# A change to a kernel

A Trainium2 kernel in raw Bass. Each change is traced through the code before it is run; then its result is given, and at the end why.

## The inputs

From the reference program:

~~~python
D_MODEL = 1024
BATCH = 1
SEQ = 512
DEPTH = 2
DEC_BATCH = 8
DEC_SEQ = 4
PAST_LEN = 2048
PAGE_SIZE = 128
HEAD_DIM = 64
D_A = D_MODEL // 2
D_B = D_MODEL // 2
N_HEADS_B = D_B // HEAD_DIM
CONV_A = 3
D_C = D_MODEL
CONV_C = 31
D_FF = ((8 * D_MODEL // 3 + 127) // 128) * 128
CONV_FFN = 3
Q_BLOCK = 128
N_EVEN = (DEPTH + 1) // 2
N_ODD = DEPTH // 2
EPS = 1e-6
D_IN0 = 3 * D_A + 3 * D_B + N_HEADS_B
kernel_name = 'hybrid_shortconv_fox_conformer_convffn_step'
_drawn_inputs = setup_inputs
def setup_inputs(seed: int = 0) -> dict:
    key = jax.random.key(seed)
    ks = jax.random.split(key, 32)
    n_pages = PAST_LEN // PAGE_SIZE
    n_used = DEC_BATCH * n_pages
    n_pool = n_used + n_used // 4
    def nrm(k, shape, scale):
        return jax.random.normal(k, shape, jnp.float32) * scale
    return {
        'x_prompt': nrm(ks[0], (BATCH, SEQ, D_MODEL), 1.0),
        'x_sample': nrm(ks[1], (DEC_BATCH, DEC_SEQ, D_MODEL), 1.0),
        'cache_k': nrm(ks[2], (N_EVEN, n_pool, PAGE_SIZE, N_HEADS_B, HEAD_DIM), 1.0),
        'cache_v': nrm(ks[3], (N_EVEN, n_pool, PAGE_SIZE, N_HEADS_B, HEAD_DIM), 1.0),
        'cache_logf': jax.nn.log_sigmoid(3.0 + nrm(ks[4], (N_EVEN, n_pool, PAGE_SIZE, N_HEADS_B), 1.0)),
        'page_table': jax.random.permutation(ks[5], n_pool)[:n_used].reshape(DEC_BATCH, n_pages).astype(jnp.int32),
        'state_conv_a': nrm(ks[6], (N_EVEN, DEC_BATCH, CONV_A - 1, D_A), 1.0),
        'state_conv_c': nrm(ks[7], (N_ODD, DEC_BATCH, CONV_C - 1, D_C), 1.0),
        'state_ffn': nrm(ks[8], (DEPTH, DEC_BATCH, CONV_FFN - 1, D_FF), 1.0),
        'norm_mix0': 1.0 + nrm(ks[9], (N_EVEN, D_MODEL), 0.02),
        'w_in0': nrm(ks[10], (N_EVEN, D_MODEL, D_IN0), D_MODEL ** -0.5),
        'b_forget': 3.0 + nrm(ks[11], (N_EVEN, N_HEADS_B), 0.1),
        'conv_a_w': nrm(ks[12], (N_EVEN, CONV_A, D_A), CONV_A ** -0.5),
        'q_norm': 1.0 + nrm(ks[13], (N_EVEN, HEAD_DIM), 0.02),
        'k_norm': 1.0 + nrm(ks[14], (N_EVEN, HEAD_DIM), 0.02),
        'w_out0': nrm(ks[15], (N_EVEN, D_A + D_B, D_MODEL), (D_A + D_B) ** -0.5),
        'norm_mix1': 1.0 + nrm(ks[16], (N_ODD, D_MODEL), 0.02),
        'w_pw1': nrm(ks[17], (N_ODD, D_MODEL, 2 * D_C), D_MODEL ** -0.5),
        'b_pw1': nrm(ks[18], (N_ODD, 2 * D_C), 0.02),
        'conv_c_w': nrm(ks[19], (N_ODD, CONV_C, D_C), CONV_C ** -0.5),
        'conv_c_b': nrm(ks[20], (N_ODD, D_C), 0.02),
        'ln_c_g': 1.0 + nrm(ks[21], (N_ODD, D_C), 0.02),
        'ln_c_b': nrm(ks[22], (N_ODD, D_C), 0.02),
        'w_pw2': nrm(ks[23], (N_ODD, D_C, D_MODEL), D_C ** -0.5),
        'norm_ffn': 1.0 + nrm(ks[24], (DEPTH, D_MODEL), 0.02),
        'w_up': nrm(ks[25], (DEPTH, D_MODEL, 2 * D_FF), D_MODEL ** -0.5),
        'conv_ffn_w': nrm(ks[26], (DEPTH, CONV_FFN, D_FF), CONV_FFN ** -0.5),
        'w_down': nrm(ks[27], (DEPTH, D_FF, D_MODEL), D_FF ** -0.5),
    }
def setup_inputs(seed=0):
    import zlib
    import numpy as np
    out = dict(_drawn_inputs(seed))
    spreads = {}
    factors = {'q_norm': 8.0,
     'k_norm': 2.933,
     'b_pw1': 2.722,
     'conv_c_b': 3.29,
     'ln_c_g': 5.359,
     'ln_c_b': 6.418}
    for name, (base, spread) in spreads.items():
        noise = np.random.default_rng([zlib.crc32(name.encode()), seed]).standard_normal(out[name].shape)
        drawn = base * np.exp(spread * noise) if base else spread * noise
        out[name] = __import__('jax').numpy.asarray(drawn.astype(out[name].dtype))
    for name, factor in factors.items():
        out[name] = (out[name] * factor).astype(out[name].dtype)
    return out
~~~

## The kernel

This version passes the check below. Parts that the changes do not touch are left out, as marked.

~~~python
from contextlib import ExitStack, contextmanager
import concourse.bass as bass
from concourse import mybir
F32 = mybir.dt.float32
F32R = mybir.dt.float32r
I32 = mybir.dt.int32
ALU = mybir.AluOpType
ACT = mybir.ActivationFunctionType
AX = mybir.AxisListType
ds = bass.ds
P = 128
D = 1024
DC = D // P
TP = 512
NB, NT = 8, 4
TS = NB * NT
T = TP + TS
HT = T // 2
NH, HD = 8, 64
PG = 16
NPOOL = 160
DFF = 2816
FC = DFF // P
HALF = (12, 10)
CA, CF, CC = 3, 3, 31
# ... lines 26 to 32 stand in the diff
FT = 2 + 2 * NB
class Steps:
    def __init__(self):
        self.base, self.local, self.i, self.per = 0, 0, None, 0
    def tick(self):
        self.local += 1
        return self.now()
# ... lines 40 to 43 left out
    def loop(self, eng, start, end, per):
        self.base += self.local - start * per
        self.local = 0
        with eng.Fori(start, end) as i:
            self.i, self.per = i, per
            yield i
        assert self.local == per, (self.local, per)
        self.base += end * per
        self.local, self.i, self.per = 0, None, 0
# ... lines 53 to 57 left out
        self.slab1 = slab0 + self.slabs
# ... lines 59 to 64 left out
def plan():
    phases, slab = {}, 0
    groups = {False: 0, True: DC}
    rows = [("qkv", 3, DC, 1), ("gates", 3, DC, 1), ("out", 2, DC, 1)]
# ... lines 69 to 76 left out
def param_rows():
    at, rows = 0, {}
# ... lines 79 to 81 left out
        rows[name] = (at, n)
# ... lines 83 to 91 left out
def build(nc, a, o):
    ph = plan()
    order = list(ph.values())
    prow, n_rows = param_rows()
    with ExitStack() as ctx:
        sem = lambda name: ctx.enter_context(nc.semaphore(name))
        top = [SCRATCH]
        def place(name, shape, dt, at=None):
            size = 4
            for n in shape[1:]:
                size *= n
            if at is None:
                at = top[0]
                top[0] += (size + 31) // 32 * 32
            assert at + size <= 229344, name
            return nc.alloc_sbuf_tensor_at(name, shape, dt, offset=at), at
        CH = T * 4
        x, _ = place("x", [P, DC, T], F32)
        xa_h, xa_at = place("xa_h", [P, DC, T], F32R)
        xa_l, _ = place("xa_l", [P, DC, T], F32R)
        h_h, hh_at = place("h_h", [P, HALF[0], T], F32R)
        h_l, hl_at = place("h_l", [P, HALF[0], T], F32R)
        w_raw, raw_at = place("w_raw", [P, SLOTS, DC * P], F32)
        w_h, wh_at = place("w_h", [P, SLOTS, DC * P], F32R)
        w_l, wl_at = place("w_l", [P, SLOTS, DC * P], F32R)
        ident, _ = place("ident", [P, P], F32)
        ones, _ = place("ones", [P, P], F32)
        head_ones, _ = place("head_ones", [P, P], F32)
        causal, _ = place("causal", [P, P], F32)
        later, _ = place("later", [P, P], F32)
        params, _ = place("params", [P, n_rows], F32)
        r_all, _ = place("r_all", [P, T], F32)
        ssum, ss_at = place("ssum", [P, T], F32)
        sq, sq_at = place("sq", [P, 2, T], F32)
        tmp, tmp_at = place("tmp", [P, 2, T], F32)
        base = top[0]
# ... lines 128 to 140 stand in the diff
        fw_h, _ = place("fw_h", [P, DC, NH], F32R)
        fw_l, _ = place("fw_l", [P, DC, NH], F32R)
        ext_a, _ = place("ext_a", [P, 4, NB, CA - 1 + NT], F32)
# ... lines 144 to 157 stand in the diff
        lf_k, _ = place("lf_k", [P, NH * NB, PG], F32, kt_at + 4096)
        suf, _ = place("suf", [P, NH * NB, PG], F32, vt_at)
        pgix, _ = place("pgix", [P, 1], I32, vt_at + 4096)
        fz, _ = place("fz", [NH, T], F32, kt_at)
        fe, _ = place("fe", [NH, T], F32, kt_at + CH)
        seg, _ = place("seg", [NH, T], F32, kt_at + 2 * CH)
        cmask, _ = place("cmask", [NH, 2, TP], F32, kt_at)
        logf, _ = place("logf", [NH, T], F32, vt_at)
        cum, _ = place("cum", [NH, T], F32, vt_at + CH)
        cnm, _ = place("cnm", [NH, NH, TS], F32, vt_at + 2 * CH)
        k_row, _ = place("k_row", [P, 2, 4 * P], F32, hh_at + 8 * CH)
        s_row, _ = place("s_row", [TS, 2, 4 * P], F32, hh_at + 8 * CH + 4096)
        a_row, _ = place("a_row", [2 * NB, 4 * P], F32, sc_at)
        a_out, _ = place("a_out", [FT, 4 * P], F32, sc_at)
        sb, _ = place("sb", [P, 4, TP], F32, hl_at + 8 * CH)
        pt, _ = place("pt", [P, 2, TP], F32, ss_at)
        q_s, _ = place("q_s", [P, TP], F32, ss_at + 4096)
        k_s, _ = place("k_s", [P, TP], F32, ss_at + 6144)
        v_s, _ = place("v_s", [P, 4, P], F32, ss_at + 8192)
        top[0] = base
        gate, _ = place("gate", [P, 2, T], F32)
        cv, _ = place("cv", [P, 2, T], F32)
        sl, _ = place("sl", [P, 2, T], F32)
        sr, sr_at = place("sr", [P, 2, T], F32)
        ext_f, _ = place("ext_f", [P, FC, NB, CF - 1 + NT], F32)
        tail_f, _ = place("tail_f", [P, FC, FT], F32)
        f_row, fr_at = place("f_row", [FT, DFF], F32)
        yc, yc_at = place("yc", [P, DC, T], F32)
        y_row, _ = place("y_row", [P, 2, D], F32, yc_at)
        ua, _ = place("ua", [P, 2, T], F32, base)
        u, _ = place("u", [P, 2, T], F32, base + 2 * CH)
        sg, _ = place("sg", [P, 2, T], F32, base + 4 * CH)
        prod, _ = place("prod", [P, TS, CC], F32, sr_at)
        ext_c, _ = place("ext_c", [P, DC, NB, CC - 1 + NT], F32, hh_at + 8 * CH)
        c_row, _ = place("c_row", [4 * (CC - 1), 2, D], F32, hl_at + 8 * CH)
        tail_c, _ = place("tail_c", [P, DC, UT], F32, fr_at)
        u_row, _ = place("u_row", [UT, D], F32, fr_at + 4096)
        pair = [nc.alloc_psum_tensor(f"pair{n}", [P, 2, 512], F32) for n in range(2)]
        psum_s = nc.alloc_psum_tensor("psum_s", [P, 2, 512], F32)
        bank = [nc.alloc_psum_tensor(f"bank{n}", [P, 512], F32) for n in range(2)]
        pb = [pair[0][:, 0, :], pair[0][:, 1, :], pair[1][:, 0, :], pair[1][:, 1, :]]
        s_raw = [sem(f"raw{j}") for j in range(SLOTS)]
        s_hi, s_lo = sem("hi"), sem("lo")
        s_slab = sem("slab")
        s_free = sem("free")
        s_prm, s_xld, s_st, s_fw, s_ix, s_lf = (sem(n) for n in (
            "params_in", "x_in", "state_in", "fw_in", "index_in", "logf_in"))
        s_cst = sem("constants")
        s_tp = sem("x_turned")
        s_xnew = sem("x_new")
        s_sq, s_ss, s_stat = sem("squares"), sem("added"), sem("sums")
        s_xhi, s_xlo = sem("xa_high"), sem("xa_low")
        s_var, s_rt, s_r = sem("variance"), sem("root"), sem("inv_root")
        s_dve = sem("dve_step")
        s_ya, s_cv, s_sl, s_sr, s_hhi, s_hlo = (sem(n) for n in (
            "y_a", "conv", "silu", "silu_r", "h_high", "h_low"))
        s_out, s_rowdma, s_aout = sem("written"), sem("row_written"), sem("a_written")
        s_misc, s_miscd = sem("short"), sem("short_read")
        s_suf, s_fz, s_fe, s_cum, s_cm, s_cbp, s_cb = (sem(n) for n in (
# ... lines 217 to 223 stand in the diff
        s_sm, s_p, s_lp, s_l = (sem(n) for n in ("shifted", "exps", "exps_added", "exps_summed"))
        s_pvp, s_oev, s_rec = sem("page_valued"), sem("values_read"), sem("inv_sum")
        s_qd = sem("q_side_by_side")
        s_qs, s_s, s_sb, s_pe = (sem(n) for n in ("pair_copied", "p_scored", "p_biased", "p_exp"))
        s_sbr, s_pn, s_ptt, s_ptc, s_po, s_pod = (sem(n) for n in (
            "p_read", "p_norm", "p_turned", "p_tcopied", "p_valued", "p_out"))
        s_rows, s_rowsd = sem("rows_turned"), sem("rows_read")
        s_fst, s_fstd = sem("state_turned"), sem("state_read")
        s_sig, s_u, s_ux, s_mu, s_xc, s_ty, s_s32 = (sem(n) for n in (
# ... lines 233 to 236 left out
        par = lambda name, k: params[:, ds(k + prow[name][0], 1)]
        R = {}
# ... lines 239 to 265 left out
                if tiles is None or phase is ph["gates"]:
# ... lines 267 to 269 left out
        def _(sp):
# ... lines 271 to 304 left out
            sp.dma_start(pgix[:, :], a["page_table"].rearrange("b (p a) -> (b p) a", a=1)).then_inc(s_ix, 16)
# ... lines 306 to 308 left out
            with sp.Fori(1, 3) as i:
                for j in range(4):
                    load(ph["qkv"], i, j, cols(w_in, i * 512 + (1536 + j * P)))
            for i, at in enumerate((512, 1024, 0)):
                for j in range(4):
                    load(ph["gates"], i, j, cols(w_in, at + j * P))
            for j in range(4):
# ... lines 316 to 323 stand in the diff
                place_, arrived = ((k_pg, s_k) if cache == "cache_k" else (v_pg, s_v))
                if not first:
# ... lines 326 to 332 stand in the diff
                sp.wait_ge(s_rowsd, R["kv"] + 2 * t + 1)
                out(o["p_k"][0, 0, t * P:(t + 1) * P].rearrange("t h d -> t (h d)"), k_row[:, t % 2, :], s_rowdma)
                sp.wait_ge(s_rowsd, R["kv"] + 2 * t + 2)
                out(o["p_v"][0, 0, t * P:(t + 1) * P].rearrange("t h d -> t (h d)"), v_tok[:, t, :])
            sp.wait_ge(s_rowsd, R["kv"] + 10)
            out(o["s_k"][0].rearrange("b t h d -> (b t) (h d)"), s_row[:, 0, :])
            out(o["s_v"][0].rearrange("b t h d -> (b t) (h d)"), s_row[:, 1, :])
            sp.wait_ge(s_miscd, 9)
            with nc.allow_non_contiguous_dma(reason="32-byte rows of log forgets"):
                out(o["p_logf"][0, 0].rearrange("(t p) h -> p t h", p=P), lf_row[:, 0:4, :])
# ... lines 343 to 365 stand in the diff
                up, down = a["w_up"][l], a["w_down"][l]
                sp.wait_ge(s_xhi, 8 * NORM["out" if l == 0 else "pw2"] + 1)
                sp.wait_ge(s_out, 16 * n_out[0])
                sp.dma_start(f_row[0:2 * NB, :], a["state_ffn"][l].rearrange("b t d -> (b t) d")).then_inc(s_st, 16)
                for half in range(2):
                    pu, pd, k0 = ph[f"up{l}{half}"], ph[f"down{l}{half}"], half * HALF[0]
# ... lines 372 to 383 left out
            sp.wait_ge(s_slab, ph["down01"].slab1)
# ... lines 385 to 409 left out
        def _(pool):
# ... lines 411 to 423 left out
            g.affine_select(out=ident[:, :], in_=ident[:, :], compare_op=ALU.not_equal, fill=1.0, base=0,
                            pattern=[[-1, P]], channel_multiplier=1).then_inc(s_cst, 1)
            g.affine_select(out=causal[:, :], in_=causal[:, :], compare_op=ALU.is_ge, fill=MASKED, base=0,
                            pattern=[[-1, P]], channel_multiplier=1).then_inc(s_cst, 1)
            g.affine_select(out=later[:, :], in_=later[:, :], compare_op=ALU.is_gt, fill=0.0, base=0,
                            pattern=[[-1, P]], channel_multiplier=1).then_inc(s_cst, 1)
            g.affine_select(out=nbias[:, :, :, :], in_=nbias[:, :, :, :], compare_op=ALU.is_ge, fill=MASKED, base=0,
                            pattern=[[-NT, NB], [0, NH], [0, NT]], channel_multiplier=1).then_inc(s_cst, 1)
            pool.wait_ge(s_cst, 14)
            g.affine_select(out=nbias[:, :, :, :], in_=nbias[:, :, :, :], compare_op=ALU.is_ge, fill=MASKED, base=0,
                            pattern=[[NT, NB], [0, NH], [1, NT]], channel_multiplier=-1).then_inc(s_cst, 1)
# ... lines 435 to 439 left out
            g.tensor_tensor(fw_l[:, :, :], fw[:, :, :], fw_h[:, :, :].bitcast(F32), ALU.subtract).then_inc(s_fw, 1)
            def split_low(turn, slot, tiles):
                n = tiles * P
                pool.wait_ge(s_hi, turn * 4 + (slot + 1))
                g.tensor_tensor(w_l[:, slot, 0:n], w_raw[:, slot, 0:n], w_h[:, slot, 0:n].bitcast(F32),
                                ALU.subtract).then_inc(s_lo, 1)
            for slot in range(3):
                split_low(0, slot, DC)
            for phase in (ph["qkv"], ph["gates"]):
                def turn(i, last, phase=phase):
# ... lines 450 to 455 stand in the diff
                for j in range(4):
                    ahead(split_low, ph["out"], i, j, last)
            turns(pool, ph["out"], turn)
            def ffn(l):
                for half in range(2):
                    pu, pd = ph[f"up{l}{half}"], ph[f"down{l}{half}"]
# ... lines 462 to 484 left out
        def _(act):
            A = nc.scalar.activation
# ... lines 487 to 524 left out
            for i in range(3):
                for j in range(4):
                    ahead(split_high, ph["gates"], i, j, i == 2)
                    c = 4 * i + j
                    if c < 8:
# ... lines 530 to 532 left out
                        A(sq[:, c % 2, :], qkv[:, c, :], ACT.Square).then_inc(s_qsq, 1)
                        act.wait_ge(s_hv, c + 1)
                        A(tmp[:, c % 2, :], tmp[:, c % 2, :], ACT.Sqrt).then_inc(s_hrt, 1)
                    else:
                        m = c - 8
                        act.wait_ge(s_ya, m + 1)
                        A(h_h[:, m, :], g4[:, m, :], ACT.Copy).then_inc(s_hhi, 1)
            for h in range(NH):
                act.wait_ge(s_cbp, h + 1)
                A(cb[:, h, :], bank[(h + 1) % 2][:, :], ACT.Copy).then_inc(s_cb, 1)
            for t in range(5):
                for kv in range(2):
# ... lines 545 to 554 left out
                    A(dst, bank[kv][0:n, :], ACT.Copy).then_inc(s_rowsd, 1)
            act.wait_ge(s_qk, 8)
            act.wait_ge(s_rowsd, R["kv"] + 10)
# ... lines 558 to 564 stand in the diff
                    n = (w + 1) * P
                    act.wait_ge(s_ptt, b * 4 + (w + 1))
                    if not (isinstance(b, int) and b * 4 + w < 2):
                        act.wait_ge(s_po, b * 4 + (w - 1))
                    A(pt[:, w % 2, 0:n], pb[3][:, 0:n], ACT.Copy).then_inc(s_ptc, 1)
# ... lines 570 to 579 stand in the diff
                    if bb == 0 and p == 1:
                        A(v_s[:, :, :], v_tok[:, :, ds(i * P, P)], ACT.Copy).then_inc(s_qs, 1)
                    if p % 4 == 2:
# ... lines 583 to 587 left out
                    if p == 6 and not (isinstance(b, int) and b == 0):
                        batch_exps(b - 1, 1 - bb)
                turned_p(3)
            batch(0, 0)
            batch(0, 1)
# ... lines 593 to 603 stand in the diff
                split_high(ph["out"].slab0 // 4, slot, DC)
            def residual(phase, stage):
                def turn(i, last):
                    for j in range(4):
                        ahead(split_high, phase, i, j, last)
# ... lines 609 to 613 left out
            def rows_of(n, parts, group, dst):
                act.wait_ge(s_rows, group + 1)
                A(dst, bank[(group) % 2][0:parts, 0:n], ACT.Copy).then_inc(s_rowsd, 1)
            def ffn(l):
                root(SQ["out" if l == 0 else "pw2"])
                for half in range(2):
                    pu, pd = ph[f"up{l}{half}"], ph[f"down{l}{half}"]
                    def turn(i, last):
                        for j in range(4):
# ... lines 623 to 625 left out
                            if j % 2 == 0:
# ... lines 627 to 629 left out
                                A(sl[:, b, :], cv[:, b, :], ACT.Silu).then_inc(s_sl, 1)
# ... lines 631 to 677 left out
        def _(dve):
# ... lines 679 to 843 left out
            def bias(b, w):
                n = (w + 1) * P
                dve.wait_ge(s_s, b * 4 + (w + 1))
                V.scalar_tensor_tensor(sb[:, w, 0:n], pb[2][:, 0:n], small[:, ds(b + (160 + w * NH), 1)],
                                       flat(cb[:, ds(b, 1), 0:n]), ALU.add, ALU.subtract).then_inc(s_sbr, 1)
                dve.wait_ge(s_sbr, b * 4 + (w + 1))
                V.tensor_tensor(sb[:, w, n - P:n], sb[:, w, n - P:n], causal[:, :], ALU.add).then_inc(s_dve, 1)
                st.tick()
                after()
                V.tensor_reduce(rmax[:, w:w + 1], sb[:, w, 0:n], AX.X, ALU.max, negate=True).then_inc(s_sb, 1)
            def norm(b, w):
                n = (w + 1) * P
                dve.wait_ge(s_pe, b * 4 + (w + 1))
                V.reciprocal(rinv[:, w:w + 1], rsum[:, w:w + 1]).then_inc(s_dve, 1)
                st.tick()
                after()
                V.tensor_scalar(sb[:, w, 0:n], sb[:, w, 0:n], rinv[:, w:w + 1], None, ALU.mult).then_inc(s_pn, 1)
            wide = lambda ap, n: ap.unsqueeze(1).to_broadcast([P, n, 32])
            def logits(b):
                dve.wait_ge(s_sc, b + 1)
                V.tensor_tensor(sc[:, 0:PG, :].rearrange("p g (h q) -> p (g h) q", q=NT),
                                psum_s[:, 0, :].rearrange("p (g q) -> p g q", q=NT),
                                dk[:, ds(b, 1), :, :].rearrange("p b g h -> p (b g h)").unsqueeze(2)
                                .to_broadcast([P, PG * NH, NT]), ALU.add).then_inc(s_dve, 1)
                st.tick()
                V.tensor_tensor(sc[0:TS, PG, :], bank[1][0:TS, 256:288],
                                nbias[:, ds(b, 1), :, :].rearrange("p b h q -> p (b h q)"), ALU.add).then_inc(s_sev, 1)
                dve.wait_ge(s_sev, b + 1)
                after()
                V.tensor_tensor(sc[:, :, :].rearrange("p g (h q) -> p g h q", q=NT),
                                sc[:, :, :].rearrange("p g (h q) -> p g h q", q=NT),
                                cn_all[:, :, ds(b, 1), :].rearrange("p h b t -> p (h b) t").unsqueeze(1)
                                .to_broadcast([P, PG + 1, NH, NT]), ALU.add).then_inc(s_dve, 1)
                st.tick()
                after()
                V.tensor_reduce(m1, sc[:, :, :].rearrange("p g x -> p x g"), AX.X, ALU.max).then_inc(s_m1, 1)
            def biggest(b):
                dve.wait_ge(s_mt, b + 1)
                V.tensor_reduce(gmax, bank[1][0:32, 0:P], AX.X, ALU.max).then_inc(s_dve, 1)
                st.tick()
                after()
                V.tensor_scalar(diag, ident[0:32, 0:32], gmax, None, ALU.mult).then_inc(s_dg, 1)
            def shift(b):
                dve.wait_ge(s_mb, b + 1)
                V.tensor_tensor(sc[:, :, :], sc[:, :, :], wide(bank[1][:, P:P + 32], PG + 1), ALU.subtract)\
# ... lines 889 to 938 stand in the diff
            biggest(NB - 1)
            shift(NB - 1)
# ... lines 941 to 947 stand in the diff
                V.tensor_tensor(h_l[:, 4 + c, :], qkv[:, c, :], h_h[:, 4 + c, :].bitcast(F32), ALU.subtract)\
                 .then_inc(s_hlo, 1)
            def residual(phase, stage):
# ... lines 951 to 953 left out
                with dve.Fori(0, phase.turns) as i:
                    for q in range(per_turn):
                        m = i * per_turn + q
                        dve.wait_ge(s_slab, phase.slab(i, (q + 1) * phase.per_group - 1) + 1)
                        V.tensor_tensor(halves(flat(x[:, ds(m, 1), :])), gview(q % 2), halves(flat(x[:, ds(m, 1), :])),
                                        ALU.add).then_inc(s_xnew, 1)
# ... lines 960 to 963 left out
            def ffn(l):
                dve.wait_ge(s_fst, 1 + 5 * l)
                V.tensor_copy(ext_f[:, :, :, 0:CF - 1].rearrange("p c b t -> p c b t"),
                              bank[0][:, 0:FC * 2 * NB].rearrange("p (c b t) -> p c b t", c=FC, b=NB)).then_inc(s_fstd, 1)
# ... lines 968 to 1097 left out
        def _(pe):
# ... lines 1099 to 1174 left out
            for t in range(DC):
                for n, (w, v) in enumerate(((fw_h, xa_h), (fw_h, xa_l), (fw_l, xa_h))):
                    for half in range(2):
                        ins = mm(psum_s[0:NH, half, 0:HT], w[:, t, :], v[:, t, half * HT:(half + 1) * HT],
# ... lines 1179 to 1181 left out
            for i in range(3):
                for j in range(4):
                    slab(p, i, j, xa)
                    c = 4 * i + j
                    if c < 8:
# ... lines 1187 to 1191 left out
                        for half in range(2):
                            ins = mm(psum_s[:, half, 0:HT], head_ones[:, :], sq[:, c % 2, half * HT:(half + 1) * HT],
# ... lines 1194 to 1209 left out
            for c in range(4):
                ins = tr(bank[0][0:FT, c * P:(c + 1) * P], tail_a[:, c, :], ident[:, :])
            ins.then_inc(s_misc, 1)
            for h in range(NH):
# ... lines 1214 to 1217 left out
                mm(bank[(h + 1) % 2][:, :], ones[0:NH, :], cmask[:, h % 2, :], start=True, stop=True).then_inc(s_cbp, 1)
            pe.wait_ge(s_qk, 8)
            pe.wait_ge(s_cb, NH)
            for t in range(5):
                for kv in range(2):
# ... lines 1223 to 1225 left out
                    for c in range(4):
                        ins = tr(bank[kv][0:n, c * P:(c + 1) * P], qkv[:, 4 + 4 * kv + c, t * P:t * P + n], ident[:, :])
                    ins.then_inc(s_rows, 1)
            pe.wait_ge(s_rowsd, R["kv"] + 10)
            pe.wait_ge(s_free, ph["gates"].group1)
            def p_score(b, bb, w):
                n = (w + 1) * P
                rows = slice(HD * bb, HD * bb + HD)
                mm(pb[2][:, 0:n], q_s[rows, w * P:(w + 1) * P], k_s[rows, 0:n], start=True, stop=True).then_inc(s_s, 1)
            def p_turn(b, w):
                pe.wait_ge(s_pn, b * 4 + (w + 1))
                for kb in range(w + 1):
                    ins = tr(pb[3][:, kb * P:(kb + 1) * P], sb[:, w, kb * P:(kb + 1) * P], ident[:, :])
                ins.then_inc(s_ptt, 1)
            def p_value(b, bb, w):
                pe.wait_ge(s_ptc, b * 4 + (w + 1))
                rows = slice(HD * bb, HD * bb + HD)
                for kb in range(w + 1):
# ... lines 1244 to 1260 stand in the diff
                tr(bank[1][0:32, 0:P], m1, ident[:, :]).then_inc(s_mt, 1)
            def max_spread(b):
                pe.wait_ge(s_dg, b + 1)
# ... lines 1264 to 1282 stand in the diff
                before = not (known and b == 0)
                for p in range(PG):
                    if before and p == 2:
                        max_turn(b - 1)
                    if before and p == 4:
                        max_spread(b - 1)
                    if before and p == 8:
                        exp_sums(b - 1)
                    turn_page(b, p)
# ... lines 1292 to 1300 stand in the diff
                        score_page(b, p - 1)
                    if p % 4 == 0 and p:
                        if p == 4 and bb == 0:
                            pe.wait_ge(s_qs, i * 3 + 3)
                            if not known:
                                pe.wait_ge(s_pod, i)
                        p_value(b, bb, p // 4 - 1)
                    if p % 4 == 1:
                        if p == 1 and bb == 0:
                            pe.wait_ge(s_qs, i * 3 + 2)
                        p_score(b, bb, p // 4)
                    if p % 4 == 3:
                        p_turn(b, p // 4)
                score_page(b, PG - 1)
                for c in range(4):
                    ins = mm(bank[1][0:TS, 256 + c * 8:256 + c * 8 + 8], qkv[:, 4 + c, TP:T],
                             q_diag[:, c, ds(b, 1), :].rearrange("p a x -> p (a x)"), start=True, stop=True)
                ins.then_inc(s_sc, 1)
                p_value(b, bb, 3)
            batch(0, 0)
            batch(0, 1)
            with pe.Fori(1, NB // 2) as i:
# ... lines 1323 to 1325 left out
            for p in range(4):
                value_page(NB - 2, 0, 8 + p)
            max_spread(NB - 1)
# ... lines 1329 to 1337 stand in the diff
                    if k not in seen:
                        seen.add(k)
                        ready(k)
# ... lines 1341 to 1352 left out
            low_ready = lambda base: lambda k: pe.wait_ge(s_hlo, base + k + 1)
            xa_ready = lambda n: lambda k: pe.wait_ge(s_xlo, 8 * n + k + 1)
            gemm(ph["out"], hid, low_ready(HB["out"]))
            def rows_out(group, src, parts, n, busy):
                if busy:
                    pe.wait_ge(s_rowsd, group - 1)
                for c in range(n):
                    ins = tr(bank[group % 2][0:parts, c * P:(c + 1) * P], src(c), ident[:, :])
                ins.then_inc(s_rows, 1)
            def ffn(l):
                pe.wait_ge(s_st, 16 * (2 if l == 0 else 5))
                for c in range(FC):
                    ins = tr(bank[0][:, c * 2 * NB:(c + 1) * 2 * NB], f_row[0:2 * NB, c * P:(c + 1) * P],
# ... lines 1366 to 1377 left out
            for q in range(4):
                if q >= 2:
                    pe.wait_ge(s_fstd, 1 + q - 1)
                for c in range(2):
                    for k in range(2):
                        ins = tr(bank[q % 2][:, c * 240 + k * 120:c * 240 + k * 120 + 120],
# ... lines 1384 to 1430 left out
~~~

## The check

Each version is built for the chip and then run in the instruction-level simulator with its race detector on. The run must end, and the outputs must be finite and agree with the reference within bounds. A version can fail by a data race, a semaphore race, a deadlock, NaN or inf, wrong values, a read of memory that it has not written, or a refusal by the build. The simulator fills memory that was never written with NaN and refuses most reads of bytes that still belong to an earlier tile. The race detector takes semaphore waits and drains, with what follows from them, as order. Queue order serves between TensorE's matmuls and transposes, except in the row-tile case below; on another engine it does not order a compute instruction's write after an earlier compute instruction's read, whatever the distance. It also counts as data races, when nothing orders them, two engines on one PSUM bank and 32-partition quadrant, reads included; two matmuls from different row tiles of one tiling mode into one bank and quadrant; and two Pool instructions in which different Q7 cores both read or both write the same 16 partitions, the cores being counted from each operand's start partition. A wait on an engine's compute instruction covers its earlier compute instructions. Most reads of SBUF or PSUM bytes last written under another tensor's name are refused, padding included.

## Change 1, to the kernel above

~~~diff
--- before.py
+++ after.py
@@ -26,7 +26,7 @@
 EPS = 1e-6
 MASKED = -1e30
 SLOTS = 4
-KS = 8
+KS, VS = 8, 8
 SCRATCH = 1024
 NQ = T - TP
 UT = (CC - 1) + TS
@@ -128,13 +128,21 @@
         x_rows, _ = place("x_rows", [P, 5, D], F32, hh_at)
         p_rows, _ = place("p_rows", [P, 4, P], F32, hh_at + 5 * D * 4)
         qkv, _ = place("qkv", [P, 12, T], F32)
-        kt, kt_at = place("kt", [P, 4, 4 * P], F32)
+        kt_h, kt_at = place("kt_h", [P, 2, 4 * P], F32R)
+        kt_l, _ = place("kt_l", [P, 2, 4 * P], F32R)
         v_tok, vt_at = place("v_tok", [P, 4, 4 * P], F32)
         sc, sc_at = place("sc", [P, PG + 1, 32], F32)
-        pr, _ = place("pr", [P, 2, PG + 1, 32], F32, hh_at + 4 * CH)
+        pr, _ = place("pr", [P, PG + 1, 32], F32, hl_at + 4 * CH)
+        pr_h, _ = place("pr_h", [P, 2, PG + 1, 32], F32R, hh_at + 4 * CH)
+        pr_l, _ = place("pr_l", [P, 2, PG + 1, 32], F32R, hh_at + 6 * CH)
+        vn_h, _ = place("vn_h", [TS, 4 * P], F32R, hl_at + 5 * CH)
+        vn_l, _ = place("vn_l", [TS, 4 * P], F32R, hl_at + 5 * CH + 2048)
+        own, _ = place("own", [TS, 4 * P], F32, hl_at + 5 * CH + 4096)
         dk, _ = place("dk", [P, NB, PG, NH], F32)
         cn_all, _ = place("cn_all", [P, NH, NB, NT], F32)
         q_diag, _ = place("q_diag", [P, 4, NB, 8], F32)
+        qd_h, _ = place("qd_h", [P, 4, NB, 8], F32R)
+        qd_l, _ = place("qd_l", [P, 4, NB, 8], F32R)
         nbias, _ = place("nbias", [TS, NB, NH, NT], F32)
         small, _ = place("small", [P, 224], F32)
         fw, _ = place("fw", [P, DC, NH], F32)
@@ -144,14 +152,18 @@
         tail_a, _ = place("tail_a", [P, 4, FT], F32)
         lf_row, _ = place("lf_row", [P, 5, NH], F32)
         m1, gmax, diag = small[:, 0:32], small[0:32, 32:33], small[0:32, 64:96]
-        p_sum, rec = small[:, 96:128], small[:, 128:160]
+        p_sum, rec = small[:, 96:128], small[0:TS, 128:129]
+        pick = small[0:TS, 132:136]
         cq = small[:, 160:192]
         cns = small[0:TS, 192:200]
         b_f = small[0:NH, 200:201]
         rmax, rsum, rinv = small[:, 204:208], small[:, 208:212], small[:, 212:216]
         k_pg, _ = place("k_pg", [P, KS, 4 * P], F32, xa_at)
         cb, _ = place("cb", [P, NH, TP], F32, xa_at + KS * 2048)
-        v_pg, _ = place("v_pg", [P, PG, 4 * P], F32, wh_at)
+        v_pg, _ = place("v_pg", [P, VS, 4 * P], F32, wh_at)
+        blocks, _ = place("blocks", [TS, 4 * P], F32, xa_at + KS * 2048 + NH * 2048)
+        v_h, _ = place("v_h", [P, 4, 4 * P], F32R, wl_at)
+        v_l, _ = place("v_l", [P, 4, 4 * P], F32R, wl_at + 4 * 2048)
         u4, _ = place("u4", [P, 4, T], F32, hh_at + 8 * CH)
         g4, _ = place("g4", [P, 4, T], F32, hl_at + 8 * CH)
         lf_pg, _ = place("lf_pg", [P, D], F32, kt_at)
@@ -217,7 +229,11 @@
             "later_pages", "forget_in", "forget_ln", "cum", "c_masked", "c_spread", "c_copied"))
         s_qsq, s_hv, s_hrt, s_qk, s_tail = (sem(n) for n in ("qk_squares", "qk_var", "qk_root", "qk_normed", "tail"))
         s_k = [sem(f"k{n}") for n in range(KS)]
-        s_v = [sem(f"v{n}") for n in range(PG)]
+        s_v = [sem(f"v{n}") for n in range(VS)]
+        s_vh, s_vl, s_vn = sem("v_high"), sem("v_low"), sem("new_v")
+        s_kl, s_ph, s_pl = sem("page_low"), sem("exps_high"), sem("exps_low")
+        s_ow, s_owr = sem("picked"), sem("picked_read")
+        s_pick, s_blk = sem("pick"), sem("blocks")
         s_tr, s_kt, s_sp, s_sc, s_sev = (sem(n) for n in (
             "page_turned", "page_copied", "page_scored", "batch_scored", "scores_read"))
         s_m1, s_mt, s_dg, s_mb = (sem(n) for n in ("max_keys", "max_turned", "max_diag", "max_spread"))
@@ -316,8 +332,8 @@
                 load(ph["out"], 0, j, cols(w_out, j * P))
             out(o["s_conv_c"][0, :, 0:CC - 1 - NT, :], a["state_conv_c"][0, :, NT:CC - 1, :])
             sp.wait_ge(s_slab, ph["gates"].slab1)
-            def page_ids(b):
-                return nc.values_load_multi_w_load_instructions(a["page_table"][ds(b, 1), :],
+            def page_ids(b, half):
+                return nc.values_load_multi_w_load_instructions(a["page_table"][ds(b, 1), half * 8:half * 8 + 8],
                                                                 engines=(mybir.EngineType.SP,), min_val=0,
                                                                 max_val=NPOOL - 1)[1]
             def page(b, p, pid, cache, slots, done, first):
@@ -326,7 +342,7 @@
                     sp.wait_ge(done, b * PG + (p - slots + 1))
                 sp.dma_start(place_[:, p % slots, :], a[cache][0, ds(pid, 1)].rearrange("a k h d -> (a k) (h d)"))\
                   .then_inc(arrived[p % slots], 16)
-            first_ids = page_ids(0)
+            first_ids = page_ids(0, 0)
             for p in range(KS):
                 page(0, p, first_ids[p], "cache_k", KS, s_tr, True)
             for t in range(4):
@@ -343,23 +359,27 @@
                 out(o["s_logf"][0].rearrange("b t h -> (b t) h"), lf_row[0:TS, 4, :])
             out(o["p_conv_a"][0, 0], a_out[0:2, :], s_aout)
             out(o["s_conv_a"][0].rearrange("b t d -> (b t) d"), a_out[2:FT, :], s_aout)
+            first_ids = page_ids(0, 1)
             for p in range(KS, PG):
-                page(0, p, first_ids[p], "cache_k", KS, s_tr, False)
-            for p in range(PG):
-                page(0, p, first_ids[p], "cache_v", PG, s_pvp, True)
-            def batch_pages(b, with_values=True):
-                keys = page_ids(b)
-                values = page_ids(b - 1) if with_values else None
-                for p in range(PG):
-                    page(b, p, keys[p], "cache_k", KS, s_tr, False)
-                    if with_values:
-                        page(b - 1, p, values[p], "cache_v", PG, s_pvp, False)
-            batch_pages(1, False)
+                page(0, p, first_ids[p - KS], "cache_k", KS, s_tr, False)
+            def batch_pages(b, half):
+                known = isinstance(b, int)
+                keys = page_ids(b, half)
+                vb = b - 1 if half else b - 2
+                values = None if known and vb < 0 else page_ids(vb, 1 - half)
+                for p in range(8):
+                    page(b, half * 8 + p, keys[p], "cache_k", KS, s_tr, False)
+                    if values:
+                        page(vb, (1 - half) * 8 + p, values[p], "cache_v", VS, s_vl, known and vb == 0 and half == 1)
+            for half in range(2):
+                batch_pages(1, half)
             with sp.Fori(2, NB) as b:
-                batch_pages(b)
-            last_ids = page_ids(NB - 1)
-            for p in range(PG):
-                page(NB - 1, p, last_ids[p], "cache_v", PG, s_pvp, False)
+                for half in range(2):
+                    batch_pages(b, half)
+            for vb, half in ((NB - 2, 1), (NB - 1, 0), (NB - 1, 1)):
+                values = page_ids(vb, half)
+                for p in range(8):
+                    page(vb, half * 8 + p, values[p], "cache_v", VS, s_vl, False)
             for j in range(4):
                 load(ph["out"], 1, j, cols(w_out, 512 + j * P))
             def ffn(l):
@@ -450,6 +470,17 @@
                     for j in range(4):
                         ahead(split_low, phase, i, j, last)
                 turns(pool, phase, turn)
+            pool.wait_ge(s_slab, ph["gates"].slab1)
+            g.memset(blocks[:, :], 1.0).then_inc(s_blk, 1)
+            for k, (step, base, row) in enumerate(((-NT, 0, 1), (NT, NT - 1, -1))):
+                pool.wait_ge(s_blk, k + 1)
+                g.affine_select(out=blocks[:, :], in_=blocks[:, :], compare_op=ALU.is_ge, fill=0.0, base=base,
+                                pattern=[[step, NH], [0, HD]], channel_multiplier=row).then_inc(s_blk, 1)
+            with pool.Fori(0, NB * PG // VS) as i:
+                for n in range(VS):
+                    pool.wait_ge(s_vh, i * VS + (n + 1))
+                    g.tensor_tensor(v_l[:, n % 4, :], v_pg[:, n, :], v_h[:, n % 4, :].bitcast(F32), ALU.subtract)\
+                     .then_inc(s_vl, 1)
             for slot in range(3):
                 split_low(ph["out"].slab0 // 4, slot, DC)
             def turn(i, last):
@@ -558,7 +589,17 @@
             one = lambda ap: ap.rearrange("p a t -> p (a t)")
             def batch_exps(b, par):
                 act.wait_ge(s_sm, b + 1)
-                A(pr[:, par, :, :], sc[:, :, :], ACT.Exp).then_inc(s_p, 1)
+                A(pr[:, :, :], sc[:, :, :], ACT.Exp).then_inc(s_p, 1)
+                act.wait_ge(s_p, b + 1)
+                A(pr_h[:, par, :, :], pr[:, :, :], ACT.Copy).then_inc(s_ph, 1)
+            def value_high(b, p):
+                act.wait_ge(s_v[p % VS], b * 32 + 16 * (p // VS + 1))
+                if not (isinstance(b, int) and b * PG + p < 4):
+                    act.wait_ge(s_pvp, b * PG + (p - 3))
+                A(v_h[:, p % 4, :], v_pg[:, p % VS, :], ACT.Copy).then_inc(s_vh, 1)
+            act.wait_ge(s_qd, 8)
+            A(qd_h[:, :, :, :], q_diag[:, :, :, :], ACT.Copy).then_inc(s_qd, 1)
+            A(vn_h[:, :], s_row[:, 1, :], ACT.Copy).then_inc(s_vn, 1)
             def batch(i, bb):
                 b = i * 2 + bb
                 def turned_p(w):
@@ -570,10 +611,14 @@
                 for p in range(PG):
                     if p % 4 == 0 and p:
                         turned_p(p // 4 - 1)
-                    if not (isinstance(b, int) and b * PG + p < 4):
-                        act.wait_ge(s_sp, b * PG + (p - 3))
+                    if not (isinstance(b, int) and b * PG + p < 2):
+                        act.wait_ge(s_sp, b * PG + (p - 1))
                     act.wait_ge(s_tr, b * PG + (p + 1))
-                    A(kt[:, p % 4, :], pb[p % 2], ACT.Copy).then_inc(s_kt, 1)
+                    A(kt_h[:, p % 2, :], pb[p % 2], ACT.Copy).then_inc(s_kt, 1)
+                    if p < 6 and not isinstance(b, int):
+                        value_high(b - 2, p + 10)
+                    if p >= 6 and not (isinstance(b, int) and b == 0):
+                        value_high(b - 1, p - 6)
                     if bb == 0 and p == 0:
                         A(q_s[:, :], one(qkv[:, ds(i, 1), 0:TP]), ACT.Copy, scale=HD ** -0.5).then_inc(s_qs, 1)
                         A(k_s[:, :], one(qkv[:, ds(i + 4, 1), 0:TP]), ACT.Copy).then_inc(s_qs, 1)
@@ -593,11 +638,16 @@
             with act.Fori(1, NB // 2) as i:
                 batch(i, 0)
                 batch(i, 1)
+            for p in range(10, 14):
+                value_high(NB - 2, p)
             batch_exps(NB - 1, 1)
+            for p in range(14, PG):
+                value_high(NB - 2, p)
+            for p in range(PG):
+                value_high(NB - 1, p)
             act.wait_ge(s_pod, 4)
+            act.wait_ge(s_owr, NB)
             for c in range(4):
-                if c == 0:
-                    act.wait_ge(s_oev, NB)
                 A(h_h[:, 4 + c, :], qkv[:, c, :], ACT.Copy).then_inc(s_hhi, 1)
             act.wait_ge(s_pvp, NB * PG)
             for slot in range(3):
@@ -889,50 +939,66 @@
                  .then_inc(s_sm, 1)
             def total(b, par):
                 dve.wait_ge(s_p, b + 1)
-                V.tensor_reduce(p_sum, pr[:, par, :, :].rearrange("p g x -> p x g"), AX.X, ALU.add).then_inc(s_lp, 1)
+                V.tensor_reduce(p_sum, pr[:, :, :].rearrange("p g x -> p x g"), AX.X, ALU.add).then_inc(s_lp, 1)
+                dve.wait_ge(s_ph, b + 1)
+                V.tensor_tensor(pr_l[:, par, :, :], pr[:, :, :], pr_h[:, par, :, :].bitcast(F32), ALU.subtract)\
+                 .then_inc(s_pl, 1)
+            def key_low(b, p):
+                dve.wait_ge(s_kt, b * PG + (p + 1))
+                V.tensor_tensor(kt_l[:, p % 2, :], pb[p % 2], kt_h[:, p % 2, :].bitcast(F32), ALU.subtract)\
+                 .then_inc(s_kl, 1)
             def inverse(b):
                 dve.wait_ge(s_l, b + 1)
                 if not (isinstance(b, int) and b == 0):
                     dve.wait_ge(s_oev, b)
-                V.reciprocal(rec, bank[1][:, 192:224]).then_inc(s_rec, 1)
+                V.reciprocal(rec, bank[1][0:TS, 192:193]).then_inc(s_rec, 1)
             def values(b):
                 dve.wait_ge(s_pvp, b * PG + PG)
                 dve.wait_ge(s_rec, b + 1)
-                for hh in range(2):
-                    rows = slice(HD * hh, HD * hh + HD)
-                    V.tensor_tensor(qkv[rows, 0:4, ds(b * NT + TP, NT)],
-                                    bank[0][rows, 0:32].rearrange("p (c x) -> p c x", c=4)[:, :, NT * hh:NT * hh + NT],
-                                    rec[rows, :].rearrange("p (c x) -> p c x", c=4)[:, :, NT * hh:NT * hh + NT],
-                                    ALU.mult).then_inc(s_oev if hh else s_dve, 1)
-                    if not hh:
-                        st.tick()
+                if not (isinstance(b, int) and b == 0):
+                    dve.wait_ge(s_ow, b)
+                V.scalar_tensor_tensor(own[:, :], bank[0][0:TS, :], rec, blocks[:, :], ALU.mult, ALU.mult)\
+                 .then_inc(s_oev, 1)
+            def placed(b):
+                dve.wait_ge(s_ow, b + 1)
+                V.tensor_scalar(qkv[:, 0:4, ds(b * NT + TP, NT)], bank[1][:, 320:336].rearrange("p (c t) -> p c t", t=NT),
+                                1.0, None, ALU.mult).then_inc(s_owr, 1)
+            V.tensor_reduce(pick, ident[0:TS, 0:TS].rearrange("p (h t) -> p t h", t=NT), AX.X, ALU.add).then_inc(s_pick, 1)
+            dve.wait_ge(s_qd, 9)
+            V.tensor_tensor(qd_l[:, :, :, :], q_diag[:, :, :, :], qd_h[:, :, :, :].bitcast(F32), ALU.subtract)\
+             .then_inc(s_qd, 1)
+            dve.wait_ge(s_vn, 1)
+            V.tensor_tensor(vn_l[:, :], s_row[:, 1, :], vn_h[:, :].bitcast(F32), ALU.subtract).then_inc(s_vn, 1)
+            dve.wait_ge(s_blk, 3)
             dve.wait_ge(s_aout, 32)
             def batch(i, bb):
                 b = i * 2 + bb
                 known = isinstance(b, int)
+                before = not (known and b == 0)
                 if bb == 0 and not known:
                     attended(i - 1)
-                bias(b, 0)
-                if not (known and b == 0):
-                    biggest(b - 1)
-                norm(b, 0)
-                if not (known and b == 0):
-                    shift(b - 1)
-                bias(b, 1)
-                norm(b, 1)
-                if not (known and b == 0):
-                    total(b - 1, 1 - bb)
-                if not known:
-                    values(b - 2)
-                if not (known and b == 0):
-                    inverse(b - 1)
-                for w in (2, 3):
-                    bias(b, w)
-                    norm(b, w)
+                for p in range(PG):
+                    if p == 2 and before:
+                        biggest(b - 1)
+                    if p == 4 and before:
+                        shift(b - 1)
+                    key_low(b, p)
+                    if p % 4 == 1:
+                        bias(b, p // 4)
+                    if p % 4 == 2:
+                        norm(b, p // 4)
+                    if p == 6 and before:
+                        total(b - 1, 1 - bb)
+                    if p == 7 and not known:
+                        values(b - 2)
+                    if p == 8 and before:
+                        inverse(b - 1)
+                    if p == 10 and not known:
+                        placed(b - 2)
                 logits(b)
             batch(0, 0)
             batch(0, 1)
-            with st.loop(dve, 1, NB // 2, 24) as i:
+            with st.loop(dve, 1, NB // 2, 22) as i:
                 batch(i, 0)
                 batch(i, 1)
             attended(3)
@@ -941,7 +1007,9 @@
             total(NB - 1, 1)
             values(NB - 2)
             inverse(NB - 1)
+            placed(NB - 2)
             values(NB - 1)
+            placed(NB - 1)
             after()
             for c in range(4):
                 dve.wait_ge(s_hhi, 5 + c)
@@ -1244,17 +1312,20 @@
                     ins = mm(psum_s[rows, 1, w * P:(w + 1) * P], v_s[:, kb, rows], pt[:, w % 2, kb * P:(kb + 1) * P],
                              start=kb == 0, stop=kb == w)
                 ins.then_inc(s_po, 1)
-            pe.wait_ge(s_qd, 8)
+            pe.wait_ge(s_qd, 10)
+            pe.wait_ge(s_vn, 2)
+            pe.wait_ge(s_pick, 1)
             def turn_page(b, p):
                 pe.wait_ge(s_k[p % KS], b * 32 + 16 * (p // KS + 1))
                 for c in range(4):
                     ins = tr(pb[p % 2][:, c * P:(c + 1) * P], k_pg[:, p % KS, c * P:(c + 1) * P], ident[:, :])
                 ins.then_inc(s_tr, 1)
             def score_page(b, p):
-                pe.wait_ge(s_kt, b * PG + (p + 1))
+                pe.wait_ge(s_kl, b * PG + (p + 1))
                 for c in range(4):
-                    ins = mm(psum_s[:, 0, p * 32 + c * 8:p * 32 + c * 8 + 8], kt[:, p % 4, c * P:(c + 1) * P],
-                             q_diag[:, c, ds(b, 1), :].rearrange("p a x -> p (a x)"), start=True, stop=True)
+                    for n, (k, q) in enumerate(((kt_h, qd_h), (kt_h, qd_l), (kt_l, qd_h))):
+                        ins = mm(psum_s[:, 0, p * 32 + c * 8:p * 32 + c * 8 + 8], k[:, p % 2, c * P:(c + 1) * P],
+                                 q[:, c, ds(b, 1), :].rearrange("p a x -> p (a x)"), start=n == 0, stop=n == 2)
                 ins.then_inc(s_sp, 1)
             def max_turn(b):
                 pe.wait_ge(s_m1, b + 1)
@@ -1264,19 +1335,27 @@
                 mm(bank[1][:, P:P + 32], ones[0:32, :], diag, start=True, stop=True).then_inc(s_mb, 1)
             def exp_sums(b):
                 pe.wait_ge(s_lp, b + 1)
-                mm(bank[1][:, 192:224], ones[:, :], p_sum, start=True, stop=True).then_inc(s_l, 1)
-            def value_new(b, par):
                 if not (isinstance(b, int) and b == 0):
                     pe.wait_ge(s_oev, b)
+                mm(bank[1][0:TS, 192:193], p_sum, ones[:, 0:1], start=True, stop=True).then_inc(s_l, 1)
+            def values_of(p, v, n, first, last):
+                for k, (e, w) in enumerate(((pr_h, v[0]), (pr_h, v[1]), (pr_l, v[0]))):
+                    ins = mm(bank[0][0:TS, :], e[0:n, p[0], p[1], :], w, start=first and k == 0, stop=last and k == 2)
+                return ins
+            def value_new(b, par):
+                values_of((par, PG), (vn_h[:, :], vn_l[:, :]), TS, True, False)
+            def value_page(b, par, p):
+                if p == 0:
+                    pe.wait_ge(s_pl, b + 1)
+                    value_new(b, par)
+                pe.wait_ge(s_vl, b * PG + (p + 1))
+                values_of((par, p), (v_h[:, p % 4, :], v_l[:, p % 4, :]), P, False, p == PG - 1).then_inc(s_pvp, 1)
+            def own_heads(b):
+                pe.wait_ge(s_oev, b + 1)
                 for c in range(4):
-                    mm(bank[0][:, c * 8:c * 8 + 8], s_row[:, 1, c * P:(c + 1) * P], pr[0:TS, par, PG, c * 8:c * 8 + 8],
-                       start=c == 0, stop=False, skip_group_check=True)
-            def value_page(b, par, p):
-                pe.wait_ge(s_v[p], b * 16 + 16)
-                for c in range(4):
-                    ins = mm(bank[0][:, c * 8:c * 8 + 8], v_pg[:, p, c * P:(c + 1) * P], pr[:, par, p, c * 8:c * 8 + 8],
-                             start=False, stop=p == PG - 1, skip_group_check=True)
-                ins.then_inc(s_pvp, 1)
+                    ins = mm(bank[1][:, 320 + c * NT:320 + (c + 1) * NT], own[:, c * P:(c + 1) * P], pick,
+                             start=True, stop=True)
+                ins.then_inc(s_ow, 1)
             def batch(i, bb):
                 b = i * 2 + bb
                 known = isinstance(b, int)
@@ -1292,9 +1371,9 @@
                     if p < 8 and not known:
                         value_page(b - 2, bb, p + 8)
                     if p >= 8 and before:
-                        if p == 8:
-                            value_new(b - 1, 1 - bb)
                         value_page(b - 1, 1 - bb, p - 8)
+                    if p == 10 and not known:
+                        own_heads(b - 2)
                     if p == 1 and before:
                         pe.wait_ge(s_sev, b)
                     if p:
@@ -1329,9 +1408,10 @@
             for p in range(4, 8):
                 value_page(NB - 2, 0, 8 + p)
             exp_sums(NB - 1)
-            value_new(NB - 1, 1)
+            own_heads(NB - 2)
             for p in range(PG):
                 value_page(NB - 1, 1, p)
+            own_heads(NB - 1)
             def gemm(phase, moving, ready, between=None):
                 seen = set()
                 def once(k):
~~~

### Trace

Step 1. The hunks in order.
- `VS` = 8 is added.
- Placement: `kt` is split into `kt_h`/`kt_l`. `pr` moves to the h_l region, `pr_h`/`pr_l` sit over h_h, and `vn_h`, `vn_l`, `own` sit over h_l. `qd_h`/`qd_l` are new.
- `rec` shrinks and `pick` is new in `small`. `v_pg` has 8 slots, `blocks` is at the xa end, `v_h`/`v_l` are over w_l.
- Semaphores: s_v[8], s_vh, s_vl, s_vn, s_kl, s_ph, s_pl, s_ow, s_owr, s_pick, s_blk.
- SP: page ids by half; value pages released by s_vl.
- Pool: builds `blocks`, then 128 `v_l` subtractions.
- ACT: `batch_exps` copies `pr_h`; `value_high`; `kt_h` in 2 slots; new tail.
- DVE: `key_low`, `total` makes `pr_l`; `inverse`, `values` are reshaped, `placed` is new; loop tick count 24 to 22.
- PE: three-term key scores and values into bank[0][0:32,:], `exp_sums` into bank[1][0:32,192:193], `own_heads` into bank[1][:,320:336].

Step 2. Space. CH = 2176. Common part: 1024 + 17408 + 34816 + 52224 + 49152 + 2560 + 4352 + 8704 = 170240, without `params`. Attention part: 26112 + 8192 + 8192 + 2176 + 4096 + 1024 + 1024 + 2048 + 1024 + 896 + 768 + 768 + 288 + 160 = 56768. The sum is 227008. `p_rows` holds at most 512 parameter rows, so `params` is at most 2048 and the total at most 229056, under 229344.

Step 3. Overlays. `blocks` starts at xa_at + 32768 and ends at 34816, exactly the end of xa_l. `v_pg` is 16384 bytes, all of w_h; `v_h` and `v_l` fill w_l's 16384. `pr` takes hl 4CH to 5CH; `own` ends at 5CH + 6144 = 17024, below 8CH = 17408, where `sb` begins. `pr_h`/`pr_l` fill hh 4CH to 8CH, below `k_row`. All fit.

Step 4. `blocks` values: `(-NT, 0, 1)` keeps x - 4h >= 0 and `(NT, NT - 1, -1)` keeps 4h + 3 - x >= 0, so row x keeps head x//4. s_blk goes 1, 2, 3 with waits 1, 2, and DVE waits 3. `pick` sums ident over h and gives 1 where x % 4 == t. `own` transposed against `pick` gives [128, 4] per chunk, the wanted layout. Arithmetic holds.

Step 5. SP order. b=1 half 1 loads V(0, 0..7) with no release wait. b=2 half 0 loads V(0, 8..15), waiting s_vl >= 1..8. The tail loads V(6, 8..15) and V(7, 0..15). Each slot gets two loads per batch, so `b * 32 + 16 * (p // VS + 1)` is right. s_vl follows s_vh, so both readers of the slot are done.

Step 6. Could the pages deadlock? ACT at (b, 14) wants V(b-1, 8). SP issues it after K(b+1, 0), which needs s_tr >= 16b+9; ACT already had 16b+15. The s_pvp wait there is page 4, valued at PE p=12; turned page 14 implies PE p=13 is past. PE `value_page(b-1, p-8)` needs ACT two pages back. DVE `norm(w)` at p=4w+2 follows ACT's exp at the same page, and PE turns at 4w+3. No cycle.

Step 7. Key slots. `turn_page(b,p)` overwrites pb[p%2], read by ACT and by `key_low(p-2)`. PE's `score_page(p-2)` at p-1 waited s_kl, which itself follows s_kt. `kt_h` slot p%2 waits s_sp for page p-2, and `kt_l` follows s_kt. Ordered.

Step 8. `pr`: ACT's Exp waits s_sm, a DVE instruction later than `total` of the previous batch. `pr_h` parity was last read by PE one batch earlier. ACT waits s_p before copying its own result. Ordered.

Step 9. Ticks per batch: bias 4, norm 4, biggest 1, logits 2 = 11; twice is 22. The old `values` tick is gone. The assertion holds.

Step 10. bank[0]: `values(b-2)` reads it at DVE p=7; `value_new(b-1)` overwrites it at PE p=8 without a wait of its own, but `exp_sums(b-1)` just before waits `s_oev` >= b-1. That closes it.

Step 11. bank[1] has PE writing and DVE reading, and now five regions. Walking one middle batch b: `max_turn(b-1)` waits s_m1, after the read of 256:288. `max_spread` waits s_dg, after `biggest`. `exp_sums(b-1)` at p=8 waits s_lp from `total(b-1)`, after `shift(b-1)`. DVE at p=8 then runs `key_low(b,8)` and after it `inverse(b-1)`: `V.reciprocal(rec, bank[1][0:TS, 192:193])`. PE's next bank[1] write is `own_heads(b-2)` at p=10, to 128 partitions, quadrant 0 included. What orders it after that read?

Step 12. `own_heads` has only `pe.wait_ge(s_oev, b + 1)`, here s_oev >= b-1, made by `values(b-2)` at DVE p=7, before `inverse`. PE waits between: at p=8, s_k, s_pl (DVE p=6), s_vl, s_kl page 7, s_ptc; at p=9, s_k, s_vl and s_kl >= 16b+9, made by `key_low(b,8)`, which precedes `inverse` in the same trip; at p=10, s_k and s_vl >= 16(b-1)+3. That last leads through Pool to ACT's p=8 work, which has taken nothing from DVE beyond `norm(1)`. `score_page(b,9)`, whose s_kl would cover `inverse`, comes after `own_heads`. `s_rec` is waited on by DVE alone. Nothing orders the pair.

Step 13. The tail is tighter: PE runs `exp_sums(NB - 1)` and at once `own_heads(NB - 2)`, whose s_oev >= 7 was already met inside `exp_sums`. DVE's `inverse(7)` waits s_l = 8, made by that `exp_sums`. The read and the four matmuls start together. The Trainium skill's PSUM page says different columns of one bank and quadrant still collide.

Step 14. `placed(b-2)` reads 320:336 at DVE p=10; the next PE write is the new-key scores, after s_kl page 15. Ordered. At the end ACT waits s_owr >= 8 before overwriting `pr_h`/`pr_l`, and s_pvp >= 128 before w_h. Ordered.

Step 15. Operands: F32R pairs are written by ACT, DVE and Pool as F32R; `own` has one PSUM input and starts at partition 0. Each accumulation group in bank[0] and psum_s runs unbroken from start to stop. Nothing suggests a refusal or wrong values. The one fault is the unordered bank[1] pair, first possible in batch 2 and present in every schedule. The forecast is a data race through a PSUM bank conflict.

Verdict before the run: it fails with a data race (chance of passing: 5 in 100).

### Result

The version failed with a data race.

~~~text
PsumBankConflict: PSUM bank conflict (core 0): PE WRITE(bank1) and the earlier DVE READ(bank1) both use PSUM bank 7, partitions 0-31, and nothing orders them: the earlier instruction is DVE instruction #292 and engine PE is only synchronized with DVE instructions through #291.
Prior Instruction I-5534 : DVE Reciprocal wait:S[values_read]>=R[DVE_tmp_5523] out=[dt.float32@small_86_set+128:[[224, 32], [1, 1]]] in=[dt.float32@bank1_set+192:[[512, 32], [1, 1]]]  update:S[inv_sum]++1
Current Instruction I-10763 :  PE Matmult wait:S[values_read]>=R[PE_tmp_10683] out=[dt.float32@bank1_set+320:[[512, 128], [1, 4]]] in=[dt.float32@small_86_set+132:[[224, 32], [1, 4]], dt.float32@own_79_set:[[512, 32], [1, 128]]] start_tensor_calc=True stop_tensor_calc=True tile_size=(32, 128) tile_position=(0, 0) 
~~~

## Trying a fix

Steps 11 and 12 found this: DVE #292 is `inverse(b-1)` reading bank1 at 192, the PE write at 320 is `own_heads(b-2)`, and #291 is `key_low(b,8)`. Step 13's tail pair has the same fault. PE must wait `s_rec` before both.

~~~diff
--- before.py
+++ after.py
@@ -1374,4 +1374,5 @@
                         value_page(b - 1, 1 - bb, p - 8)
                     if p == 10 and not known:
+                        pe.wait_ge(s_rec, b)
                         own_heads(b - 2)
                     if p == 1 and before:
@@ -1409,4 +1410,5 @@
                 value_page(NB - 2, 0, 8 + p)
             exp_sums(NB - 1)
+            pe.wait_ge(s_rec, NB)
             own_heads(NB - 2)
             for p in range(PG):
~~~

`inverse(b-1)` raises `s_rec` to b, and `inverse(NB - 1)` raises it to NB, so each wait covers the read. Both are reachable: `inverse` needs only the earlier `exp_sums` and `values`. The next increment waits for a later `exp_sums`, so no semaphore race arises. Waiting inside `own_heads` for b + 2 would deadlock its last call. The remaining bank[1] pairs recount as ordered; values and left-out lines carry the risk. Chance of passing: 86 in 100.

The patched version passed the check.

The pass confirms that the two `s_rec` waits close the reported pair and the tail pair, though neither hunk was tested alone; the patched version was not run on a chip. It cures the fault and gives up the overlap of the reciprocal with `own_heads` and, in the tail, with the value matmuls queued behind it. "`inverse` needs only the earlier `exp_sums` and `values`" is false: in the loop its queue also puts it behind `key_low(b, 8)`, which waits for `s_kt`.

## Why change 1 failed

The rule is the check's: a PE write and a DVE read of one PSUM bank and 32-partition quadrant need order, whatever the columns. Before the change, PE's next bank[1] write after the reciprocal was the new-key scores, behind `p_turn`'s `s_pn` waits. A chip would be harmed when the accesses overlap in time (not run): the Trainium skill's PSUM page says such a pair raises a collision error and mostly spoils the read.

The trace in hindsight. The forecast was right in kind and in place. Steps 11 and 12 decided it: PE's last order from DVE before `own_heads(b - 2)` is s_kl >= 16b + 9, one instruction short of `inverse(b - 1)`. One clause of step 12 is false, that ACT's p=8 work "has taken nothing from DVE beyond `norm(1)`". ACT waits there for `s_tr` of page 8, which PE raises after `exp_sums(b - 1)` has waited for `s_oev` from `values(b - 2)`, and `values(b - 2)` comes after `norm(b, 1)`. The conclusion stands, since `values(b - 2)` still precedes `inverse(b - 1)`. Step 13's tail pair has the same cause. It was not reported, and the patched version closes it with s_rec >= 8. Step 14's claim that s_kl of page 15 orders the read by `placed` before the new-key scores holds. The pass of the patched version supports the closures of steps 3 to 10, whose lines it keeps.

To carry over. When a change adds a PE write to a PSUM bank that already holds other small results, list each VectorE or ScalarE access, read or write, to that bank and quadrant at any column, and find what orders it against the new write. For an access that comes first, that is a PE wait which follows, directly or through other engines, from an increment made by that access or by a later compute instruction or drain of its engine. A wait met by the instruction just before the read is not enough.
